# A change to a kernel

A Trainium2 kernel in raw Bass. Each change is traced through the code before it is run; then its result is given, and at the end why.

## The inputs

From the reference program:

~~~python
D_MODEL = 1024
BATCH = 1
SEQ = 256
DEPTH = 2
DEC_BATCH = 1
DEC_SEQ = 256
PAST_LEN = 128
GRID_W = 64
N_HEADS = 8
N_KV_HEADS = 2
HEAD_DIM = 64
ATTN_W = N_HEADS * HEAD_DIM
KV_W = N_KV_HEADS * HEAD_DIM
ROPE_THETA = 10000.0
Q_BLOCK = 128
POOL_WINDOWS = (2, 4, 8, 16)
POOL_GROUP = 64
POOL_W = POOL_GROUP * len(POOL_WINDOWS)
CONV_W = 256
CONV_K = 31
N_BRANCH = 3
PROJ_W = ATTN_W + 2 * KV_W + POOL_W + 2 * CONV_W + N_BRANCH * D_MODEL
D_FF = 2816
N_EXPERTS = 8
TOP_K = 2
D_FF_EXPERT = 1408
N_DENSE = (DEPTH + 1) // 2
N_MOE = DEPTH // 2
ALPHA = (2 * DEPTH) ** 0.25
BETA = (8 * DEPTH) ** -0.25
LN_EPS = 1e-5
RMS_EPS = 1e-6
kernel_name = "hybrid_gated_encoder_two_batches"
~~~

The reference program's inputs, by name, type and shape:

~~~text
x_prompt: float32 [1, 256, 1024]
x_sample: float32 [1, 256, 1024]
w_in: float32 [2, 1024, 4608]
b_gate: float32 [2, 3072]
q_norm_g: float32 [2, 64]
k_norm_g: float32 [2, 64]
w_attn_out: float32 [2, 512, 1024]
w_pool_mix: float32 [2, 4, 64, 64]
pool_scale: float32 [2, 256]
w_pool_out: float32 [2, 256, 1024]
w_dw: float32 [2, 31, 256]
b_dw: float32 [2, 256]
conv_ln_g: float32 [2, 256]
conv_ln_b: float32 [2, 256]
w_conv_out: float32 [2, 256, 1024]
w_out: float32 [2, 1024, 1024]
ln1_g: float32 [2, 1024]
ln1_b: float32 [2, 1024]
w_ff_gate: float32 [1, 1024, 2816]
w_ff_up: float32 [1, 1024, 2816]
w_ff_down: float32 [1, 2816, 1024]
w_router: float32 [1, 1024, 8]
b_router: float32 [1, 8]
w_e_gate: float32 [1, 8, 1024, 1408]
w_e_up: float32 [1, 8, 1024, 1408]
w_e_down: float32 [1, 8, 1408, 1024]
ln2_g: float32 [2, 1024]
ln2_b: float32 [2, 1024]
~~~

## The kernel

This version passes the check below. Parts that the changes do not touch are left out, as marked.

~~~python
from contextlib import ExitStack
import numpy as np
import concourse.bass as bass
from concourse import mybir
F32 = mybir.dt.float32
F32R = mybir.dt.float32r
U32 = mybir.dt.uint32
I32 = mybir.dt.int32
ALU = mybir.AluOpType
ACT = mybir.ActivationFunctionType
AX = mybir.AxisListType
P = 128
DEPTH = 2
NB, SEQ = 2, 256
TOK = NB * SEQ
TT = TOK // P
D = 1024
KD = D // P
HD = 64
POOL_WINDOWS = (2, 4, 8, 16)
CK = 31
CPAD = CK // 2
PPAD = 8
FF = 2816
FT = FF // P
NE = 8
FE = 1408
FET = FE // P
ALPHA = (2 * DEPTH) ** 0.25
# ... lines 30 to 32 left out
CH = 1024
N_PROJ, N_BR, N_OUT, N_GU, N_DN = 36, 8, 8, 2 * FT, FT
M_V, M_POOL, M_CA, M_CB, M_GATE = 5, 6, 8, 10, 12
LAYER_BASE = (0, N_PROJ + N_BR + N_OUT + N_GU + N_DN)
N_DENSE = LAYER_BASE[1] + N_PROJ + N_BR + N_OUT
RAW, SPL = 4, 3
CAP = 256
MAX_ITEMS = 11
N_ROWS = (MAX_ITEMS + 1) * CAP
ECH = 2 * FET + KD
DCH = FET * P
ERING = 10
# ... lines 45 to 48 left out
C_END = 1684
V_QG, V_KG, V_BG, V_PS, V_BDW, V_CG, V_CB, V_DW = 0, 1, 2, 26, 28, 30, 32, 34
V_L1G, V_L1B, V_L2G, V_L2B = 96, 104, 112, 120
# ... lines 52 to 78 left out
        self.eng, self.sem, self.n, self.base = eng, sem, 0, 0
    def turn(self, base):
        self.base, self.n = base, 0
# ... lines 82 to 85 left out
def build_trunk(nc, x0, x1, dense_w, expert_gu, expert_dn, consts, vecs, mix, lnrow, wr, br, xd, yd, y0, y1):
    ctx = ExitStack()
    with ctx:
        def sem(name):
            return ctx.enter_context(nc.semaphore(name))
        top = [16512]
        def at(name, shape, dt, offset=None):
            size = 4 * int(np.prod(shape[1:]))
            size = (size + 31) // 32 * 32
            if offset is None:
                offset = top[0]
                top[0] += size
            return nc.alloc_sbuf_tensor_at(name, shape, dt, offset=offset)
        def here():
            return top[0]
        cst = at("cst", [P, C_END], F32)
# ... lines 102 to 105 left out
        wrt = at("wrt", [P, KD, NE], F32)
        brt = at("brt", [P, NE], F32)
# ... lines 108 to 113 stand in the diff
        o_xth = here()
        xth = at("xth", [P, KD, TOK], F32R)
        xt32 = at("xt32", [P, KD, TOK], F32, o_xth)
        xtl = at("xtl", [P, KD, TOK], F32R)
        raw = at("raw", [P, RAW, CH], F32)
        whi = at("whi", [P, SPL, CH], F32R)
        wlo = at("wlo", [P, SPL, CH], F32R)
        o_m = here()
# ... lines 122 to 136 left out
        o_s = here()
# ... lines 138 to 145 left out
        o_al = here()
# ... lines 147 to 151 left out
        pmh = at("pmh", [P, 2, TOK], F32R)
        CW = SEQ + 2 * CPAD
        hpad = at("hpad", [P, 2, NB, CW], F32)
# ... lines 155 to 167 stand in the diff
        mx8 = at("mx8", [P, TT, NE], F32)
        ix8 = at("ix8", [P, TT, NE], U32)
        ixf = at("ixf", [P, TT, NE], F32)
        pick = at("pick", [P, 2, TT, NE], F32)
        both = at("both", [P, TT, NE], F32)
        mixk = at("mixk", [P, 2, TT], F32)
# ... lines 174 to 179 left out
        rowk = at("rowk", [P, 2, TT], F32)
        ridx = at("ridx", [P, 2, TT], U32)
# ... lines 182 to 189 left out
        eh = at("eh", [P, FET, CAP], F32)
        eb = at("eb", [P, 3, CAP], F32)
        assert here() <= o_m, (here(), o_m)
# ... lines 193 to 201 stand in the diff
        hi_done, lo_done, pe_chunk = sem("hi_done"), sem("lo_done"), sem("pe_chunk")
        act_step, dve_step, pool_step = sem("act_step"), sem("dve_step"), sem("pool_step")
        setup_done = sem("setup_done")
# ... lines 205 to 210 stand in the diff
        pads = sem("pads")
        pool_in, pool_mm, pool_mixed, pool_hi, pool_lo = (sem("pool_in"), sem("pool_mm"), sem("pool_mixed"),
# ... lines 213 to 218 left out
        p_tr, p_ta, p_tb = sem("p_tr"), sem("p_ta"), sem("p_tb")
        pv_mm, att_full, att_hi, att_lo = sem("pv_mm"), sem("att_full"), sem("att_hi"), sem("att_lo")
# ... lines 221 to 227 stand in the diff
        rt_mix = sem("rt_mix")
        zero_set = sem("zero_set")
        scattered = sem("scattered")
        rows_in, rows_tr, xg_a, xg_b = sem("rows_in"), sem("rows_tr"), sem("xg_a"), sem("xg_b")
        in_e = [sem(f"in_e{i}") for i in range(ERING)]
        e_used = sem("e_used")
# ... lines 234 to 250 stand in the diff
            return (4, 5, 6, 7, 0, 1, 2, 3)[TT * c + tt]
        block = ctx.enter_context(nc.Block())
# ... lines 253 to 260 stand in the diff
            sp.dma_start(brt[:, :], br.broadcast_to([P, NE])).then_inc(in_small, 16)
            def ln_rows(n):
                if n > 0:
# ... lines 264 to 272 stand in the diff
            sp.wait_ge(mg_lo, 2 * KD)
            def expert_chunk(e, k):
                if k < 2 * FET:
                    src = expert_gu[bass.ds(e * (2 * FET) + k, 1)].rearrange("o p n -> (o p) n")
                    dst = ring[:, k % ERING, 0:CH]
                else:
                    src = expert_dn[bass.ds(e * KD + (k - 2 * FET), 1)].rearrange("o p n -> (o p) n")
                    dst = ring[:, k % ERING, 0:DCH]
                sp.dma_start(dst, src).then_inc(in_e[k % ERING], 16)
            for k in range(ECH):
                if k >= ERING:
                    sp.wait_ge(e_used, k - ERING + 1)
# ... lines 285 to 287 left out
            sp.wait_ge(rt_tab, 1)
            turns = sp.value_load(tab[0:1, 24:25], min_val=NE, max_val=MAX_ITEMS)
            with sp.Fori(1, turns) as j:
                e = sp.value_load(tab[0:1, bass.ds(j, 1)], min_val=0, max_val=NE - 1)
# ... lines 292 to 302 stand in the diff
            def split(g):
                if g >= N_DENSE:
                    return
                act.wait_ge(in_ring[g % RAW], 16 * (g // RAW + 1))
                if g >= SPL:
                    act.wait_ge(pe_chunk, g - SPL + 1)
                nc.scalar.activation(whi[:, g % SPL, :], raw[:, g % RAW, :], ACT.Copy).then_inc(hi_done, 1)
            def ln_sqrt(n):
                for tt in range(TT):
                    act.wait_ge(ln_mv, TT * n + tt + 1)
# ... lines 313 to 333 stand in the diff
                if m <= 4:
                    nc.scalar.activation(qk[:, m, :], src[:, :], ACT.Copy)
                    if m >= 2:
                        act.wait_ge(rms_ms, 5 * L + m - 1)
                    last = nc.scalar.activation(sq[:, m % 2, :], src[:, :], ACT.Square)
                elif m == M_V:
                    last = nc.scalar.activation(vt[:, :], src[:, :], ACT.Copy)
                elif m < M_CA:
                    act.wait_ge(pads, L + 1)
                    last = nc.scalar.activation(upad[:, m - M_POOL, :, PPAD:PPAD + SEQ], halves(src[:, :]), ACT.Copy)
                elif m < M_CB:
                    last = nc.scalar.activation(hpad[:, m - M_CA, :, CPAD:CPAD + SEQ], halves(src[:, :]), ACT.Copy,
# ... lines 346 to 352 left out
            def side(L, m):
# ... lines 354 to 371 left out
                if s >= 1 and s % 2 == 1 and s // 2 < 8:
# ... lines 373 to 376 left out
                    for q in range(4):
                        a, qt = q // 2, q % 2
                        last = nc.scalar.activation(prob[:, q, :], bank[3 + a][:, qt * SEQ:(qt + 1) * SEQ], ACT.Exp,
                                                    bias=smx[:, 1, q:q + 1], scale=HD ** -0.5,
                                                    accum_out=smx[:, 2, q:q + 1])
                    last.then_inc(sc_exp, 1)
                if s >= 3 and s % 2 == 1 and s // 2 - 1 < 8:
# ... lines 384 to 387 left out
                    nc.scalar.activation(probt[:, 0], bank[5][:, :].rearrange("p (s q) -> p s q", s=2),
                                         ACT.Copy).then_inc(p_ta, 1)
                if s >= 4 and s % 2 == 0 and s // 2 - 2 < 8:
                    u = s // 2 - 2
# ... lines 392 to 399 stand in the diff
                    nc.scalar.activation(atth[:, mt, cols], att32[:, mt, cols], ACT.Copy).then_inc(att_hi, 1)
                if s == 19:
                    act.wait_ge(conv_cent, 2 * L + 2)
                    for ti in range(2):
                        last = nc.scalar.activation(csq[:, ti, :], cv[:, ti, :], ACT.Square)
                    last.then_inc(conv_sq, 1)
                if s == 21:
                    act.wait_ge(conv_var, L + 1)
                    nc.scalar.activation(crs[:, 0, :], bank[4][:, :], ACT.Sqrt, bias=eps[:, 0:1]).then_inc(conv_sd, 1)
                if s == 22:
                    for ti in range(2):
                        act.wait_ge(conv_nrm, 2 * L + ti + 1)
                        step(nc.scalar.activation(cv[:, ti, :], cv[:, ti, :], ACT.Identity,
# ... lines 413 to 428 stand in the diff
                    split(base + m + 2)
                    side(L, m)
                    proj_out(L, m)
                for j in range(N_BR):
# ... lines 433 to 446 stand in the diff
                        act.wait_ge(ff_lo, f - 2)
                    nc.scalar.activation(fb[:, f % 3, :], bank[2 * (f % 2)][:, :], ACT.Tanh,
                                         scale=0.5).then_inc(ff_th, 1)
# ... lines 450 to 459 stand in the diff
            def load_rows(j):
                act.dma_start(rows[:, :, :], xd[bass.ds(j * CAP, CAP)].rearrange("(s p) d -> p s d", p=P)
                              ).then_inc(rows_in, 16)
            def store_rows(j):
                act.dma_start(yd[bass.ds(j * CAP, CAP)].rearrange("(s p) d -> p s d", p=P), yrows[:, :, :]
                              ).then_inc(e_out, 16)
# ... lines 466 to 474 left out
            with act.Fori(0, turns) as j:
# ... lines 476 to 486 left out
                for d in range(KD):
                    act.wait_ge(e_used, j * ECH + (2 * FET + d + 1))
                    nc.scalar.activation(yt[:, d, :], bank[d % 2][:, 0:CAP], ACT.Copy).then_inc(e_yt, 1)
                act.wait_ge(e_yr, j * KD + (KD + 1))
                store_rows(j)
            act.wait_ge(e_out, turns * 16 + 16)
            act.sem_inc(all_stored, 1)
            for tt in range(TT):
# ... lines 495 to 500 stand in the diff
            V = nc.vector
            def lo(g):
                if g >= N_DENSE:
                    return
                dve.wait_ge(hi_done, g + 1)
# ... lines 506 to 539 stand in the diff
                r, x = rms[:, i % 2, :], qk[:, i, :]
                step(V.reciprocal(r, r))
# ... lines 542 to 545 left out
                V.tensor_tensor(x, x, shuf[:, 0, :], ALU.add).then_inc(roped, 1)
            def taps(L):
                for k in range(CK):
                    for ti in range(2):
                        src = hpad[:, ti, :, k:k + SEQ]
# ... lines 551 to 561 left out
            def side(L, m, tap):
# ... lines 563 to 609 left out
                if s == 21:
                    dve.wait_ge(conv_sd, L + 1)
                    step(V.reciprocal(crs[:, 1, :], crs[:, 0, :]))
                    for ti in range(2):
                        V.tensor_tensor(cv[:, ti, :], cv[:, ti, :], crs[:, 1, :], ALU.mult).then_inc(conv_nrm, 1)
                if s == 22:
                    for ti in range(2):
                        dve.wait_ge(conv_z, 2 * L + ti + 1)
                        V.scalar_tensor_tensor(cv[:, ti, :], csq[:, ti, :], 1.0, cv[:, ti, :], ALU.add,
# ... lines 619 to 632 stand in the diff
                for m in range(N_PROJ):
                    lo(base + m + 2)
                    side(L, m, tap)
                for ti in range(2):
                    dve.wait_ge(conv_hi, 2 * L + ti + 1)
                    V.tensor_tensor(cvl[:, ti, :], cv[:, ti, :], cvh[:, ti, :], ALU.subtract).then_inc(conv_lo, 1)
                for j in range(N_BR):
                    lo(base + N_PROJ + j + 2)
                    dve.wait_ge(pe_chunk, base + N_PROJ + j + 1)
                    dve.wait_ge(proj_evac, N_PROJ * (L + 1))
                    if j >= 2:
                        dve.wait_ge(mg_lo, KD * L + j - 1)
                    for i in range(3):
                        ins = V.scalar_tensor_tensor(mrg[:, j % 2, i, :], gates[:, 8 * i + j, :], 1.0,
                                                     bank[3 * (j % 2) + i][:, :], ALU.add, ALU.mult)
# ... lines 648 to 658 stand in the diff
                    dve.wait_ge(ff_th, f + 1)
                    b = fb[:, f % 3, :]
                    step(V.scalar_tensor_tensor(b, b, 1.0, bank[2 * (f % 2)][:, :], ALU.add, ALU.mult))
                    lo(g0 + 2 * f + 3)
                    dve.wait_ge(pe_chunk, g0 + 2 * f + 2)
# ... lines 664 to 679 stand in the diff
                step(V.tensor_tensor(pick[:, k], i8.unsqueeze(1).broadcast_to([P, TT, NE]),
                                     ixf[:, :, k:k + 1].broadcast_to([P, TT, NE]), ALU.is_equal))
            V.tensor_tensor(both[:, :, :], pick[:, 0], pick[:, 1], ALU.add).then_inc(rt_both, 1)
            V.tensor_tensor(etmp[:, 0, :], mx8[:, :, 1], mx8[:, :, 0], ALU.subtract).then_inc(rt_d, 1)
# ... lines 684 to 703 left out
            step(V.tensor_tensor(row[:, :, :], row[:, :, :], pos[:, :, :], ALU.add))
            step(V.tensor_tensor(row[:, :, :], row[:, :, :], e256.unsqueeze(1).broadcast_to([P, TT, NE]), ALU.add))
# ... lines 706 to 712 stand in the diff
            V.tensor_scalar(tabf[:, 24:25], cum[:, 7:8], float(NE), None, ALU.add)
            step(V.tensor_tensor(t48[:, :, :], before.unsqueeze(1).broadcast_to([P, 4, NE]),
# ... lines 715 to 738 left out
            with dve.Fori(0, turns) as j:
# ... lines 740 to 750 left out
                for d in range(KD):
                    dve.wait_ge(e_ytr, j * KD + (d + 1))
                    if d == 0:
                        dve.wait_ge(e_out, 16 * j + 16)
                    V.tensor_copy(yrows[:, :, d * P:(d + 1) * P], bank[2 + d % 2][:, 0:2 * P].rearrange(
                        "p (s n) -> p s n", s=2)).then_inc(e_yr, 1)
# ... lines 757 to 800 stand in the diff
                G.memset(hpad[:, :, :, CPAD + SEQ:CW], 0.0).then_inc(pads, 1)
                if L == 1:
                    affine(1)
                pool.wait_ge(proj_evac, N_PROJ * L + M_CA)
                for ti in range(2):
                    G.tensor_tensor(psa[:, ti, :, 1:PW], upad[:, ti, :, 0:PW - 1], upad[:, ti, :, 1:PW],
                                    ALU.add).then_inc(pool_step, 1)
# ... lines 808 to 817 left out
                for ti in range(2):
                    for h in range(2):
# ... lines 820 to 822 left out
                        src = (psa, psb)[h]
# ... lines 824 to 829 left out
                for j in range(N_BR):
                    pool.wait_ge(br_gated, KD * L + j + 1)
                    m = mrg[:, j % 2]
# ... lines 833 to 893 stand in the diff
                    pe.wait_ge(proj_evac, N_PROJ * L + i + 1)
# ... lines 895 to 898 left out
                if m == 6:
                    pe.wait_ge(proj_evac, N_PROJ * L + M_V + 1)
# ... lines 901 to 964 left out
                    ins.then_inc(conv_var, 1)
# ... lines 966 to 976 stand in the diff
                pe.wait_ge(proj_evac, N_PROJ * (L + 1))
                pe.wait_ge(conv_lo, 2 * (L + 1))
                for j in range(N_BR):
                    g = base + N_PROJ + j
                    pe.wait_ge(lo_done, g + 1)
# ... lines 982 to 984 left out
                    for i, (ah, al, n) in enumerate(((atth, attl, 4), (pmh, pml, 2), (cvh, cvl, 2))):
                        for t in range(n):
                            wh, wl = wtile(g, k)
# ... lines 988 to 990 left out
                    ins.then_inc(pe_chunk, 1)
# ... lines 992 to 994 left out
                token_rows(base + N_PROJ + N_BR, N_OUT // 2, xth, xtl, merged)
# ... lines 996 to 1019 stand in the diff
            ins.then_inc(rt_logit, 1)
# ... lines 1021 to 1095 left out
    parts = np.split(w, 8, axis=axis)
# ... lines 1097 to 1104 left out
    for L in range(DEPTH):
# ... lines 1106 to 1123 left out
    for L in range(DEPTH):
# ... lines 1125 to 1136 left out
    ins = {
        "x0": a["x_prompt"], "x1": a["x_sample"], "dense_w": dense, "expert_gu": np.concatenate(gus),
        "expert_dn": np.concatenate(dns), "consts": shape_constants(), "vecs": vecs, "mix": mix, "lnrow": lnrow,
        "wr": a["w_router"], "br": a["b_router"],
    }
    ins = {k: np.ascontiguousarray(v) for k, v in ins.items()}
# ... lines 1143 to 1145 left out
    xd = nc.dram_tensor("item_rows", (N_ROWS, D), F32, kind="Internal").ap()
    yd = nc.dram_tensor("item_results", (N_ROWS, D), F32, kind="Internal").ap()
    y0 = nc.dram_tensor("y0", (1, SEQ, D), F32, kind="ExternalOutput").ap()
    y1 = nc.dram_tensor("y1", (1, SEQ, D), F32, kind="ExternalOutput").ap()
    build_trunk(nc, xd=xd, yd=yd, y0=y0, y1=y1, **aps)
    r = run_bass_kernel_spmd(nc, [ins], core_ids=[0])
    return r.results[0]["y0"], r.results[0]["y1"]
~~~

## The check

Each version is built for the chip and then run in the instruction-level simulator with its race detector on. The run must end, and the outputs must be finite and agree with the reference within bounds. A version can fail by a data race, a semaphore race, a deadlock, NaN or inf, wrong values, a read of memory that it has not written, or a refusal by the build. The simulator fills memory that was never written with NaN and refuses most reads of bytes that still belong to an earlier tile.

## Change 1, to the kernel above

~~~diff
--- before.py
+++ after.py
@@ -108,6 +108,7 @@
         stats = at("stats", [P, TT, 2, 6], F32)
         mv = at("mv", [P, TT, 2], F32)
         rstd = at("rstd", [P, TT], F32)
+        nmr = at("nmr", [P, TT], F32)
         smx = at("smx", [P, 4, 4], F32)
         lngb = at("lngb", [P, 2, D], F32)
         X = at("X", [P, TT, D], F32)
@@ -155,13 +156,14 @@
         o_cl = here()
         cv = at("cv", [P, 2, TOK], F32)
         cvl = at("cvl", [P, 2, TOK], F32R, o_cl)
+        o_cvh = here()
         cvh = at("cvh", [P, 2, TOK], F32R)
         assert here() <= nc.sbuf_usable_end, here()
-        xs = at("xs", [P, 2, TOK], F32, o_s)
+        xs = at("xs", [P, 4, SEQ], F32, o_s)
         hh = at("hh", [P, FT, TOK], F32R, o_m)
         hl = at("hl", [P, FT, TOK], F32R, o_m + FT * 2048)
         fb = at("fb", [P, 3, TOK], F32, o_m + 2 * FT * 2048)
-        assert o_m + 2 * FT * 2048 + 6144 <= here()
+        assert o_m + 2 * FT * 2048 + 6144 <= o_cvh
         top[0] = o_m
         ring = at("ring", [P, ERING, DCH], F32)
         lg = at("lg", [P, TT, NE], F32)
@@ -193,9 +195,10 @@
         yt = at("yt", [P, KD, CAP], F32, o_xth)
         yrows = at("yrows", [P, 2, D], F32, o_xth + 8192)
         yg = at("yg", [P, 2, TT, D], F32, o_m)
-        zero = at("zero", [P, 2048], F32, o_al)
+        zero = at("zero", [P, D], F32, o_cvh)
         bank = [ctx.enter_context(nc.psum_tensor(f"bank{i}", [P, 512], F32)) for i in range(8)]
-        in_x = sem("in_x")
+        in_x = [sem(f"in_x{b}") for b in range(NB)]
+        in_cst = sem("in_cst")
         in_small = sem("in_small")
         in_ln = sem("in_ln")
         in_ring = [sem(f"in_raw{i}") for i in range(RAW)]
@@ -205,6 +208,7 @@
         ln_mv, ln_sd, ln_norm = sem("ln_mv"), sem("ln_sd"), sem("ln_norm")
         xt_tr, xs_full, xt_hi, xt_lo = sem("xt_tr"), sem("xs_full"), sem("xt_hi"), sem("xt_lo")
         x_affine = sem("x_affine")
+        rows_mm = sem("rows_mm")
         proj_evac = sem("proj_evac")
         rms_ms, rms_sd, roped = sem("rms_ms"), sem("rms_sd"), sem("roped")
         v_tr, v_tok = sem("v_tr"), sem("v_tok")
@@ -221,7 +225,10 @@
         br_gated, br_sum, mg_hi, mg_lo = sem("br_gated"), sem("br_sum"), sem("mg_hi"), sem("mg_lo")
         z_done = sem("z_done")
         ff_th, ff_h, ff_hi, ff_lo = sem("ff_th"), sem("ff_h"), sem("ff_hi"), sem("ff_lo")
-        xt_full = sem("xt_full")
+        xt_full_a, xt_full_b = sem("xt_full_a"), sem("xt_full_b")
+        rt_row = sem("rt_row")
+        x_scaled = sem("x_scaled")
+        out_norm, out_pool = sem("out_norm"), sem("out_pool")
         zeroed, rt_logit, rt_both, rt_cnt, rt_e, rt_tab = (sem("zeroed"), sem("rt_logit"), sem("rt_both"),
                                                           sem("rt_cnt"), sem("rt_e"), sem("rt_tab"))
         rt_d = sem("rt_d")
@@ -234,17 +241,27 @@
         e_th, e_h, e_yt, e_ytr, e_yr, e_out = (sem("e_th"), sem("e_h"), sem("e_yt"), sem("e_ytr"), sem("e_yr"),
                                                sem("e_out"))
         all_stored = sem("all_stored")
-        gathered = sem("gathered")
+        gathered = [sem(f"gathered{tt}") for tt in range(TT)]
         out_done = sem("out_done")
         y_ready = sem("y_ready")
         ident = cst[:, C_ID:C_ID + P]
+        zero2 = zero[:, :].unsqueeze(1).broadcast_to([P, 2, D])
         cos2 = cst[:, C_COS:C_COS + SEQ].unsqueeze(1).broadcast_to([P, NB, SEQ])
         sin2 = cst[:, C_SIN:C_SIN + SEQ].unsqueeze(1).broadcast_to([P, NB, SEQ])
         def halves(ap):
             return ap.rearrange("p (b t) -> p b t", b=NB)
         def vcol(layer, c):
             return vec[:, layer, c:c + 1]
-        n_xt = [8 * i for i in range(5)]
+        xt_banks = ((0, 1, 2, 3, 4, 5, 6, 7), (6, 7, 0, 1, 2, 3, 4, 5), (4, 5, 6, 7, 0, 1, 2, 3),
+                    (6, 7, 0, 1, 2, 3, 4, 5))
+        def xt_bank(n, h, k):
+            return bank[xt_banks[n][4 * h + k // 2]][:, (k % 2) * SEQ:(k % 2 + 1) * SEQ]
+        def n_tr(n, h, k):
+            return 8 * n + 4 * h + k // 2 + 1
+        def n_lo(n, h=1, k=KD - 1):
+            return 16 * n + KD * h + k + 1
+        def n_hi(n, h, k):
+            return KD * h + k + 1 if n == 0 else 16 + 8 * (n - 1) + 4 * h + k // 2 + 1
         def out_bank(c, tt, per):
             if per == N_OUT // 2:
                 return (6, 7, 0, 1, 2, 3, 4, 5)[TT * c + tt]
@@ -253,8 +270,12 @@
         @block.sync
         def _(sp):
             for b, src in ((0, x0), (1, x1)):
-                sp.dma_start(X[:, 2 * b:2 * b + 2, :], src.rearrange("o (t p) d -> p (o t) d", p=P)).then_inc(in_x, 16)
-            sp.dma_start(cst[:, :], consts).then_inc(in_small, 16)
+                sp.dma_start(X[:, 2 * b:2 * b + 2, :], src.rearrange("o (t p) d -> p (o t) d", p=P)
+                             ).then_inc(in_x[b], 16)
+                if b == 0:
+                    sp.dma_start(cst[:, :], consts).then_inc(in_cst, 16)
+            for g in range(RAW):
+                sp.dma_start(raw[:, g, :], dense_w[g]).then_inc(in_ring[g], 16)
             sp.dma_start(vec[:, :, :], vecs).then_inc(in_small, 16)
             sp.dma_start(mixw[:, :, :, :], mix).then_inc(in_small, 16)
             sp.dma_start(wrt[:, :, :], wr.rearrange("o (k p) e -> p (o k) e", p=P)).then_inc(in_small, 16)
@@ -264,9 +285,8 @@
                     sp.wait_ge(x_affine, TT * n)
                 sp.dma_start(lngb[:, :, :], lnrow[n:n + 1].broadcast_to([P, 2, D])).then_inc(in_ln, 16)
             ln_at = {LAYER_BASE[0] + 40: 0, LAYER_BASE[0] + 100: 1, LAYER_BASE[1] + 40: 2}
-            for g in range(N_DENSE):
-                if g >= RAW:
-                    sp.wait_ge(lo_done, g - RAW + 1)
+            for g in range(RAW, N_DENSE):
+                sp.wait_ge(lo_done, g - RAW + 1)
                 sp.dma_start(raw[:, g % RAW, :], dense_w[g]).then_inc(in_ring[g % RAW], 16)
                 if g in ln_at:
                     ln_rows(ln_at[g])
@@ -292,11 +312,14 @@
                 for k in range(ECH):
                     sp.wait_ge(e_used, j * ECH + (k - ERING + 1))
                     expert_chunk(e, k)
-            sp.wait_ge(y_ready, 2)
-            sp.dma_start(y0.rearrange("o (t p) d -> p (o t) d", p=P), X[:, 0:2, :]).then_inc(out_done, 16)
-            sp.wait_ge(y_ready, 4)
-            sp.dma_start(y1.rearrange("o (t p) d -> p (o t) d", p=P), X[:, 2:4, :]).then_inc(out_done, 16)
-            sp.wait_ge(out_done, 32)
+            for tt in (2, 3, 0, 1):
+                if tt < 2:
+                    sp.wait_ge(out_pool, tt + 1)
+                else:
+                    sp.wait_ge(y_ready, tt - 1)
+                dst = (y0, y1)[tt // 2]
+                sp.dma_start(dst[0, (tt % 2) * P:(tt % 2 + 1) * P, :], X[:, tt, :]).then_inc(out_done, 16)
+            sp.wait_ge(out_done, 16 * TT)
         @block.scalar
         def _(act):
             step = Step(act, act_step)
@@ -313,21 +336,26 @@
                     nc.scalar.activation(rstd[:, tt:tt + 1], mv[:, tt, 1:2], ACT.Sqrt,
                                          bias=eps[:, 0:1]).then_inc(ln_sd, 1)
             def xt_evac(n, layer, gcol, bcol):
-                for k in range(KD):
-                    act.wait_ge(xt_tr, n_xt[n] + k + 1)
-                    if n == 3:
-                        nc.scalar.activation(xt32[:, k, :], bank[k][:, :], ACT.Identity, scale=vcol(layer, gcol + k),
-                                             bias=vcol(layer, bcol + k)).then_inc(xt_full, 1)
-                        continue
-                    if k >= 2:
-                        act.wait_ge(xt_lo, n_xt[n] + k - 1)
-                    if n == 0:
-                        nc.scalar.activation(xs[:, k % 2, :], bank[k][:, :], ACT.Copy).then_inc(xs_full, 1)
-                    else:
-                        nc.scalar.activation(xs[:, k % 2, :], bank[k][:, :], ACT.Identity, scale=vcol(layer, gcol + k),
-                                             bias=vcol(layer, bcol + k)).then_inc(xs_full, 1)
-                    act.wait_ge(xs_full, n_xt[n] + k + 1)
-                    nc.scalar.activation(xth[:, k, :], xs[:, k % 2, :], ACT.Copy).then_inc(xt_hi, 1)
+                for h in range(2):
+                    for k in range(KD):
+                        act.wait_ge(xt_tr, n_tr(n, h, k))
+                        src, cols, i = xt_bank(n, h, k), slice(h * SEQ, (h + 1) * SEQ), KD * h + k
+                        if n == 0:
+                            nc.scalar.activation(xth[:, k, cols], src, ACT.Copy).then_inc(xt_hi, 1)
+                            continue
+                        gain, bias = vcol(layer, gcol + k), vcol(layer, bcol + k)
+                        if n == 3:
+                            if k % 2 == 0:
+                                nc.scalar.activation(xt32[:, k, cols], src, ACT.Identity, scale=gain,
+                                                     bias=bias).then_inc(xt_full_a, 1)
+                            continue
+                        if i >= 4:
+                            act.wait_ge(xt_lo, 16 * n + i - 3)
+                        nc.scalar.activation(xs[:, i % 4, :], src, ACT.Identity, scale=gain,
+                                             bias=bias).then_inc(xs_full, 1)
+                        if k % 2 == 0:
+                            act.wait_ge(xs_full, 16 * (n - 1) + i + 1)
+                            nc.scalar.activation(xth[:, k, cols], xs[:, i % 4, :], ACT.Copy).then_inc(xt_hi, 1)
             def proj_out(L, m):
                 act.wait_ge(pe_chunk, LAYER_BASE[L] + m + 1)
                 src = bank[m % 3]
@@ -392,8 +420,6 @@
                     b, mt = u // 4, u % 4
                     act.wait_ge(pv_mm, 8 * L + u + 1)
                     cols = slice(b * SEQ, (b + 1) * SEQ)
-                    if L == 0 and u == 0:
-                        act.wait_ge(e_out, 16)
                     nc.scalar.activation(att32[:, mt, cols], bank[7][:, 0:SEQ], ACT.Copy,
                                          scale=0.5).then_inc(att_full, 1)
                     act.wait_ge(att_full, 8 * L + u + 1)
@@ -413,16 +439,16 @@
                                                   scale=hvec[:, L, 26 + ti:27 + ti], bias=hvec[:, L, 28 + ti:29 + ti]))
                         nc.scalar.activation(csq[:, ti, :], cv[:, ti, :], ACT.Tanh, scale=2.0).then_inc(conv_z, 1)
                 if s == 23:
+                    if L == 1:
+                        act.wait_ge(e_out, 16)
                     for ti in range(2):
                         act.wait_ge(conv_act, 2 * L + ti + 1)
                         nc.scalar.activation(cvh[:, ti, :], cv[:, ti, :], ACT.Copy).then_inc(conv_hi, 1)
-            act.wait_ge(zero_set, 1)
-            act.dma_start(yd[NE * CAP:(NE + 1) * CAP].rearrange("(p s) d -> p (s d)", p=P), zero[:, :]).then_inc(e_out, 16)
-            act.wait_ge(in_small, 80)
-            act.wait_ge(setup_done, 1)
             xt_evac(0, 0, 0, 0)
             split(0)
             split(1)
+            act.wait_ge(in_small, 64)
+            act.wait_ge(setup_done, 1)
             for L in range(DEPTH):
                 base = LAYER_BASE[L]
                 for m in range(N_PROJ):
@@ -433,14 +459,19 @@
                     split(base + N_PROJ + j + 2)
                     act.wait_ge(br_sum, KD * L + j + 1)
                     nc.scalar.activation(xth[:, j, :], mrg[:, j % 2, 0, :], ACT.Copy).then_inc(mg_hi, 1)
-                for j in range(N_OUT):
+                for j in range(N_OUT - 1):
                     split(base + N_PROJ + N_BR + j + 2)
                 ln_sqrt(2 * L)
                 xt_evac(2 * L + 1, L, V_L1G, V_L1B)
                 if L == 1:
                     break
                 g0 = base + N_PROJ + N_BR + N_OUT
+                split(g0 + 1)
                 for f in range(FT):
+                    if f == FT // 2:
+                        act.wait_ge(zero_set, 1)
+                        act.dma_start(yd[NE * CAP:(NE + 1) * CAP].rearrange("(p s) d -> p s d", p=P), zero2
+                                      ).then_inc(e_out, 16)
                     split(g0 + 2 * f + 2)
                     act.wait_ge(pe_chunk, g0 + 2 * f + 1)
                     if f >= 3:
@@ -450,10 +481,11 @@
                     split(g0 + 2 * f + 3)
                     act.wait_ge(ff_h, f + 1)
                     nc.scalar.activation(hh[:, f, :], fb[:, f % 3, :], ACT.Copy).then_inc(ff_hi, 1)
-                for k in range(N_DN):
+                for k in range(N_DN - 1):
                     split(g0 + N_GU + k + 2)
                 ln_sqrt(1)
                 xt_evac(2, L, V_L2G, V_L2B)
+                split(LAYER_BASE[1] + 1)
             act.wait_ge(rt_d, 1)
             nc.scalar.activation(etmp[:, 1, :], etmp[:, 0, :], ACT.Exp).then_inc(rt_e, 1)
             act.wait_ge(scattered, 16 * 2 * TT)
@@ -495,6 +527,10 @@
                 act.wait_ge(ln_mv, 3 * TT + tt + 1)
                 nc.scalar.activation(rstd[:, tt:tt + 1], mv[:, tt, 1:2], ACT.Sqrt,
                                      bias=eps[:, 0:1]).then_inc(ln_sd, 1)
+                if tt < 2:
+                    act.wait_ge(out_norm, tt + 1)
+                    nc.scalar.activation(X[:, tt, :], X[:, tt, :], ACT.Identity, scale=rstd[:, tt:tt + 1],
+                                         bias=nmr[:, tt:tt + 1]).then_inc(ln_norm, 1)
         @block.vector
         def _(dve):
             step = Step(dve, dve_step)
@@ -506,34 +542,47 @@
                 V.tensor_tensor(wlo[:, g % SPL, :], raw[:, g % RAW, :], whi[:, g % SPL, :],
                                 ALU.subtract).then_inc(lo_done, 1)
             def xt_low(n):
-                for k in range(KD):
-                    dve.wait_ge(xt_hi, n_xt[n] + k + 1)
-                    V.tensor_tensor(xtl[:, k, :], xs[:, k % 2, :], xth[:, k, :], ALU.subtract).then_inc(xt_lo, 1)
-            def layer_norm(n):
+                for h in range(2):
+                    for k in range(KD):
+                        cols, i = slice(h * SEQ, (h + 1) * SEQ), KD * h + k
+                        src = xt_bank(n, h, k) if n == 0 else xs[:, i % 4, :]
+                        if n > 0 and k % 2 == 1:
+                            dve.wait_ge(xs_full, 16 * (n - 1) + i + 1)
+                            step(V.tensor_copy(xth[:, k, cols], src))
+                        else:
+                            dve.wait_ge(xt_hi, n_hi(n, h, k))
+                        V.tensor_tensor(xtl[:, k, cols], src, xth[:, k, cols], ALU.subtract).then_inc(xt_lo, 1)
+            def out_rows(n, base, per, n_first):
+                for i in range(per):
+                    lo(base + i + 2)
+                dve.wait_ge(pe_chunk, base + per)
+                if n_first:
+                    dve.wait_ge(x_affine, n_first)
+                def residual(c, tt):
+                    cols = slice(c * 512, (c + 1) * 512)
+                    return V.scalar_tensor_tensor(X[:, tt, cols], X[:, tt, cols], ALPHA,
+                                                  bank[out_bank(c, tt, per)][:, :], ALU.mult, ALU.add)
                 for tt in range(TT):
-                    V.bn_stats(stats[:, tt, 0, :], X[:, tt, 0:512])
+                    ins = residual(0, tt)
+                step(ins)
+                lo(base + per + 2)
+                for tt in range(TT):
+                    ins = V.bn_stats(stats[:, tt, 0, :], X[:, tt, 0:512])
+                step(ins)
+                for i in range(1, per - 1):
+                    lo(base + per + i + 2)
+                for tt in range(TT):
+                    if tt < TT - 1:
+                        dve.wait_ge(rows_mm, (TT - 1) * n + tt + 1)
+                    else:
+                        dve.wait_ge(pe_chunk, base + 2 * per)
+                    step(residual(1, tt))
                     step(V.bn_stats(stats[:, tt, 1, :], X[:, tt, 512:1024]))
                     V.bn_aggr(mv[:, tt, :], stats[:, tt, :, :]).then_inc(ln_mv, 1)
-                for tt in range(TT):
                     dve.wait_ge(ln_sd, TT * n + tt + 1)
                     step(V.reciprocal(rstd[:, tt:tt + 1], rstd[:, tt:tt + 1]))
                     V.tensor_scalar(X[:, tt, :], X[:, tt, :], mv[:, tt, 0:1], rstd[:, tt:tt + 1],
                                     ALU.subtract, ALU.mult).then_inc(ln_norm, 1)
-            def out_rows(base, per, n_first):
-                for c in range(2):
-                    for i in range(per):
-                        lo(base + c * per + i + 2)
-                    dve.wait_ge(pe_chunk, base + (c + 1) * per)
-                    if n_first:
-                        dve.wait_ge(x_affine, n_first)
-                    for tt in range(TT):
-                        cols = slice(c * 512, (c + 1) * 512)
-                        ins = V.scalar_tensor_tensor(X[:, tt, cols], X[:, tt, cols], ALPHA,
-                                                     bank[out_bank(c, tt, per)][:, :], ALU.mult, ALU.add)
-                    ins.then_inc(z_done, 1)
-                dve.wait_ge(z_done, z_base[0] + 2)
-                z_base[0] += 2
-            z_base = [0]
             def rope(L, i):
                 dve.wait_ge(rms_sd, 5 * L + i + 1)
                 g = vcol(L, V_KG if i == 4 else V_QG)
@@ -619,14 +668,14 @@
                                                ALU.mult).then_inc(conv_act, 1)
             V.memset(eps[:, 0:1], LN_EPS)
             V.memset(eps[:, 1:2], RMS_EPS)
-            dve.wait_ge(in_small, 80)
+            xt_low(0)
+            lo(0)
+            lo(1)
+            dve.wait_ge(in_small, 64)
             for L in range(DEPTH):
                 V.tensor_scalar(hvec[:, L, 0:26], vec[:, L, V_BG:V_BG + 26], 0.5, None, ALU.mult)
                 step(V.tensor_scalar(hvec[:, L, 26:30], vec[:, L, V_CG:V_CG + 4], 0.25, None, ALU.mult))
             V.tensor_scalar(hvec[:, :, 30:32], hvec[:, :, 0:2], 1.0, None, ALU.mult).then_inc(setup_done, 1)
-            xt_low(0)
-            lo(0)
-            lo(1)
             for L in range(DEPTH):
                 base = LAYER_BASE[L]
                 tap = taps(L)
@@ -648,11 +697,11 @@
                     ins.then_inc(br_gated, 1)
                     dve.wait_ge(mg_hi, KD * L + j + 1)
                     V.tensor_tensor(xtl[:, j, :], mrg[:, j % 2, 0, :], xth[:, j, :], ALU.subtract).then_inc(mg_lo, 1)
-                out_rows(base + N_PROJ + N_BR, N_OUT // 2, 2 * TT * L)
-                layer_norm(2 * L)
+                out_rows(2 * L, base + N_PROJ + N_BR, N_OUT // 2, 2 * TT * L)
                 if L == 1:
                     break
                 xt_low(1)
+                lo(base + N_PROJ + N_BR + N_OUT + 1)
                 g0 = base + N_PROJ + N_BR + N_OUT
                 for f in range(FT):
                     lo(g0 + 2 * f + 2)
@@ -664,16 +713,24 @@
                     V.scalar_tensor_tensor(b, b, 0.5, bank[2 * (f % 2) + 1][:, :], ALU.mult, ALU.mult).then_inc(ff_h, 1)
                     dve.wait_ge(ff_hi, f + 1)
                     V.tensor_tensor(hl[:, f, :], b, hh[:, f, :], ALU.subtract).then_inc(ff_lo, 1)
-                out_rows(g0 + N_GU, N_DN // 2, TT)
-                layer_norm(1)
+                out_rows(1, g0 + N_GU, N_DN // 2, TT)
                 xt_low(2)
+                lo(LAYER_BASE[1] + 1)
+            for h in range(2):
+                for k in range(1, KD, 2):
+                    dve.wait_ge(xt_tr, n_tr(3, h, k))
+                    V.tensor_scalar(xt32[:, k, h * SEQ:(h + 1) * SEQ], xt_bank(3, h, k), vcol(1, V_L1G + k),
+                                    vcol(1, V_L1B + k), ALU.mult, ALU.add).then_inc(xt_full_b, 1)
             dve.wait_ge(rt_logit, 1)
             b0 = bank[0]
             step(V.tensor_tensor(lg[:, :, :], brt[:, :].unsqueeze(1).broadcast_to([P, TT, NE]),
                                  b0[:, 0:TT * NE].rearrange("p (t e) -> p t e", t=TT), ALU.add))
             for tt in range(TT):
-                step(V.max(mx8[:, tt, :], lg[:, tt, :]))
-                step(V.max_index(ix8[:, tt, :], mx8[:, tt, :], lg[:, tt, :]))
+                ins = V.max(mx8[:, tt, :], lg[:, tt, :])
+            step(ins)
+            for tt in range(TT):
+                ins = V.max_index(ix8[:, tt, :], mx8[:, tt, :], lg[:, tt, :])
+            step(ins)
             step(V.tensor_copy(ixf[:, :, :], ix8[:, :, :]))
             i8 = cst[:, C_I8:C_I8 + 8]
             for k in range(2):
@@ -706,7 +763,7 @@
             for k in range(2):
                 step(V.tensor_tensor(rtmp[:, :, :], row[:, :, :], pick[:, k], ALU.mult))
                 step(V.tensor_reduce(rowk[:, k, :], rtmp[:, :, :], AX.X, ALU.add))
-            step(V.tensor_copy(ridx[:, :, :], rowk[:, :, :]))
+            V.tensor_copy(ridx[:, :, :], rowk[:, :, :]).then_inc(rt_row, 1)
             step(V.memset(tabf[:, :], 0.0))
             V.tensor_copy(tabf[:, 0:8], i8)
             V.tensor_copy(tabf[:, 12:20], n0)
@@ -757,44 +814,48 @@
             final = sem("final_step")
             fin = Step(dve, final)
             dve.wait_ge(rt_mix, 1)
+            dve.wait_ge(in_ln, 64)
+            gain, bias = lngb[:, 0, :], lngb[:, 1, :]
             for tt in range(TT):
-                dve.wait_ge(gathered, 16 * 2 * TT)
-                fin(V.tensor_scalar(yg[:, 0, tt, :], yg[:, 0, tt, :], mixk[:, 0, tt:tt + 1], None, ALU.mult))
-                fin(V.scalar_tensor_tensor(yg[:, 0, tt, :], yg[:, 1, tt, :], mixk[:, 1, tt:tt + 1], yg[:, 0, tt, :],
-                                           ALU.mult, ALU.add))
-                fin(V.scalar_tensor_tensor(X[:, tt, :], X[:, tt, :], ALPHA, yg[:, 0, tt, :], ALU.mult, ALU.add))
+                x, std = X[:, tt, :], rstd[:, tt:tt + 1]
+                dve.wait_ge(x_scaled, tt + 1)
+                dve.wait_ge(gathered[tt], 32)
+                for k in range(2):
+                    fin(V.scalar_tensor_tensor(x, yg[:, k, tt, :], mixk[:, k, tt:tt + 1], x, ALU.mult, ALU.add))
                 V.bn_stats(stats[:, tt, 0, :], X[:, tt, 0:512])
                 fin(V.bn_stats(stats[:, tt, 1, :], X[:, tt, 512:1024]))
                 V.bn_aggr(mv[:, tt, :], stats[:, tt, :, :]).then_inc(ln_mv, 1)
-            dve.wait_ge(in_ln, 64)
-            for tt in range(TT):
                 dve.wait_ge(ln_sd, 3 * TT + tt + 1)
-                fin(V.reciprocal(rstd[:, tt:tt + 1], rstd[:, tt:tt + 1]))
-                fin(V.tensor_scalar(X[:, tt, :], X[:, tt, :], mv[:, tt, 0:1], rstd[:, tt:tt + 1], ALU.subtract,
-                                    ALU.mult))
-                fin(V.tensor_tensor(X[:, tt, :], X[:, tt, :], lngb[:, 0, :], ALU.mult))
-                V.tensor_tensor(X[:, tt, :], X[:, tt, :], lngb[:, 1, :], ALU.add).then_inc(y_ready, 1)
+                fin(V.reciprocal(std, std))
+                if tt < 2:
+                    V.scalar_tensor_tensor(nmr[:, tt:tt + 1], mv[:, tt, 0:1], -1.0, std, ALU.mult,
+                                           ALU.mult).then_inc(out_norm, 1)
+                else:
+                    fin(V.scalar_tensor_tensor(x, x, mv[:, tt, 0:1], gain, ALU.subtract, ALU.mult))
+                    V.scalar_tensor_tensor(x, x, std, bias, ALU.mult, ALU.add).then_inc(y_ready, 1)
         @block.gpsimd
         def _(pool):
             G = nc.gpsimd
             step = Step(pool, pool_step)
-            G.memset(zero[:, :], 0.0).then_inc(zero_set, 1)
-            pool.wait_ge(zero_set, 1)
-            for i in range(N_ROWS // 256):
-                pool.dma_start(xd[i * 256:(i + 1) * 256].rearrange("(p s) d -> p (s d)", p=P),
-                               zero[:, :]).then_inc(zeroed, 16)
-            for i in range(NE + 1, N_ROWS // 256):
-                pool.dma_start(yd[i * 256:(i + 1) * 256].rearrange("(p s) d -> p (s d)", p=P),
-                               zero[:, :]).then_inc(zeroed, 16)
-            pool.wait_ge(zeroed, 16 * (N_ROWS // 128 - NE - 1))
+            def zero_fill(L):
+                g0 = LAYER_BASE[L] + N_PROJ + N_BR + N_OUT
+                pool.wait_ge(pe_chunk, g0)
+                G.memset(zero[:, :], 0.0).then_inc(zero_set, 1)
+                pool.wait_ge(zero_set, 1)
+                parts = [(xd, i) for i in range(N_ROWS // 256)] + [(yd, i) for i in range(NE + 1, N_ROWS // 256)]
+                for n, (dst, i) in enumerate(parts):
+                    pool.wait_ge(pe_chunk, g0 + 2 + 3 * n)
+                    pool.dma_start(dst[i * 256:(i + 1) * 256].rearrange("(p s) d -> p s d", p=P),
+                                   zero2).then_inc(zeroed, 16)
+                pool.wait_ge(zeroed, 16 * len(parts))
             def affine(n):
                 pool.wait_ge(in_ln, 16 * (n + 1))
                 for tt in range(TT):
-                    pool.wait_ge(xt_tr, n_xt[n + 1] + KD)
+                    pool.wait_ge(xt_tr, n_tr(n + 1, tt // 2, KD - 1))
                     step(G.tensor_tensor(X[:, tt, :], X[:, tt, :], lngb[:, 0, :], ALU.mult))
                     G.tensor_tensor(X[:, tt, :], X[:, tt, :], lngb[:, 1, :], ALU.add).then_inc(x_affine, 1)
             for L in range(DEPTH):
-                pool.wait_ge(xt_lo, n_xt[2 * L] + KD)
+                pool.wait_ge(xt_lo, n_lo(2 * L))
                 for lo_, hi_ in ((0, PPAD), (PPAD + SEQ, PW)):
                     G.memset(upad[:, :, :, lo_:hi_], 0.0)
                 G.memset(hpad[:, :, :, 0:CPAD], 0.0)
@@ -833,61 +894,87 @@
                     step(G.tensor_tensor(m[:, 0, :], m[:, 0, :], m[:, 1, :], ALU.add))
                     G.tensor_tensor(m[:, 0, :], m[:, 0, :], m[:, 2, :], ALU.add).then_inc(br_sum, 1)
                 affine(2 * L)
-            pool.wait_ge(rt_tab, 1)
+                if L == 0:
+                    zero_fill(L)
+            pool.wait_ge(rt_row, 1)
             pool.wait_ge(x_affine, 3 * TT)
             for tt in range(TT):
                 for k in range(2):
                     pool.indirect_dma_start(out=xd, out_offset=bass.IndirectOffsetOnAxis(
                         ap=ridx[:, k, tt:tt + 1], axis=0), in_=X[:, tt, :], in_offset=None).then_inc(scattered, 16)
+            pool.wait_ge(scattered, 16 * 2 * TT)
+            for tt in range(TT):
+                G.tensor_scalar(X[:, tt, :], X[:, tt, :], ALPHA, None, ALU.mult).then_inc(x_scaled, 1)
             pool.wait_ge(all_stored, 1)
             for tt in range(TT):
                 for k in range(2):
                     pool.indirect_dma_start(out=yg[:, k, tt, :], out_offset=None, in_=yd,
                                             in_offset=bass.IndirectOffsetOnAxis(ap=ridx[:, k, tt:tt + 1], axis=0)
-                                            ).then_inc(gathered, 16)
+                                            ).then_inc(gathered[tt], 16)
+            pool.wait_ge(in_ln, 64)
+            for tt in range(2):
+                pool.wait_ge(ln_norm, 3 * TT + tt + 1)
+                step(G.tensor_tensor(X[:, tt, :], X[:, tt, :], lngb[:, 0, :], ALU.mult))
+                G.tensor_tensor(X[:, tt, :], X[:, tt, :], lngb[:, 1, :], ALU.add).then_inc(out_pool, 1)
         @block.tensor
         def _(pe):
             mm = nc.tensor.matmul
             def transposes(n):
                 if n == 0:
-                    pe.wait_ge(in_x, 32)
-                    pe.wait_ge(in_small, 80)
-                else:
-                    pe.wait_ge(ln_norm, TT * n)
-                for k in range(KD):
-                    for tt in range(TT):
-                        last = nc.tensor.transpose(bank[k][:, tt * P:(tt + 1) * P], X[:, tt, k * P:(k + 1) * P], ident)
-                    last.then_inc(xt_tr, 1)
+                    pe.wait_ge(in_cst, 16)
+                for h in range(2):
+                    if n == 0:
+                        pe.wait_ge(in_x[h], 16)
+                    else:
+                        pe.wait_ge(ln_norm, TT * (n - 1) + 2 * h + 2)
+                    for k in range(KD):
+                        for t in range(2):
+                            last = nc.tensor.transpose(xt_bank(n, h, k)[:, t * P:(t + 1) * P],
+                                                       X[:, 2 * h + t, k * P:(k + 1) * P], ident)
+                        if k % 2 == 1:
+                            last.then_inc(xt_tr, 1)
             def three(out, wh, wl, xh, xl, first, last):
                 mm(out, wh, xh, start=first, stop=False)
                 mm(out, wh, xl, start=False, stop=False)
                 return mm(out, wl, xh, start=False, stop=last)
             def wtile(g, k):
                 return whi[:, g % SPL, k * P:(k + 1) * P], wlo[:, g % SPL, k * P:(k + 1) * P]
-            def features(g, out):
+            def features(g, out, first=None):
                 pe.wait_ge(lo_done, g + 1)
                 for k in range(KD):
+                    if first is not None:
+                        pe.wait_ge(xt_lo, n_lo(first, 1, max(k, 1)))
                     wh, wl = wtile(g, k)
                     ins = three(out, wh, wl, xth[:, k, :], xtl[:, k, :], k == 0, k == KD - 1)
                 ins.then_inc(pe_chunk, 1)
             def token_rows(base, per, ah, al, ready):
+                def tile(c, i, kk, tt):
+                    g, k = base + c * per + i, 2 * i + kk
+                    wh = whi[:, g % SPL, kk * 512:(kk + 1) * 512]
+                    wl = wlo[:, g % SPL, kk * 512:(kk + 1) * 512]
+                    out = bank[out_bank(c, tt, per)][:, :]
+                    t = slice(tt * P, (tt + 1) * P)
+                    mm(out, ah[:, k, t], wh, start=(k == 0), stop=False)
+                    mm(out, ah[:, k, t], wl, start=False, stop=False)
+                    return mm(out, al[:, k, t], wh, start=False, stop=(k == 2 * per - 1))
                 for c in range(2):
-                    for i in range(per):
-                        g = base + c * per + i
-                        pe.wait_ge(lo_done, g + 1)
+                    for i in range(per if c == 0 else per - 2):
+                        pe.wait_ge(lo_done, base + c * per + i + 1)
                         for kk in range(2):
-                            k = 2 * i + kk
                             if c == 0:
-                                ready(k)
-                            wh = whi[:, g % SPL, kk * 512:(kk + 1) * 512]
-                            wl = wlo[:, g % SPL, kk * 512:(kk + 1) * 512]
+                                ready(2 * i + kk)
                             for tt in range(TT):
-                                out = bank[out_bank(c, tt, per)][:, :]
-                                t = slice(tt * P, (tt + 1) * P)
-                                mm(out, ah[:, k, t], wh, start=(k == 0), stop=False)
-                                mm(out, ah[:, k, t], wl, start=False, stop=False)
-                                ins = mm(out, al[:, k, t], wh, start=False, stop=(k == 2 * per - 1))
+                                ins = tile(c, i, kk, tt)
                         ins.then_inc(pe_chunk, 1)
+                pe.wait_ge(lo_done, base + 2 * per)
+                for tt in range(TT):
+                    for i in (per - 2, per - 1):
+                        for kk in range(2):
+                            ins = tile(1, i, kk, tt)
+                        if tt == TT - 1:
+                            ins.then_inc(pe_chunk, 1)
+                    if tt < TT - 1:
+                        ins.then_inc(rows_mm, 1)
             def side(L, m):
                 if 1 <= m <= 5:
                     i = m - 1
@@ -966,11 +1053,10 @@
             transposes(0)
             for L in range(DEPTH):
                 base = LAYER_BASE[L]
-                pe.wait_ge(xt_lo, n_xt[2 * L] + KD)
                 for m in range(N_PROJ):
                     if m >= 3:
                         pe.wait_ge(proj_evac, N_PROJ * L + m - 2)
-                    features(base + m, bank[m % 3][:, :])
+                    features(base + m, bank[m % 3][:, :], 2 * L if m == 0 else None)
                     side(L, m)
                 pe.wait_ge(att_lo, 8 * (L + 1))
                 pe.wait_ge(pool_lo, 2 * (L + 1))
@@ -996,24 +1082,20 @@
                 if L == 1:
                     break
                 transposes(1)
-                pe.wait_ge(xt_lo, n_xt[1] + KD)
                 g0 = base + N_PROJ + N_BR + N_OUT
                 for f in range(FT):
                     if f >= 2:
                         pe.wait_ge(ff_h, f - 1)
-                    features(g0 + 2 * f, bank[2 * (f % 2)][:, :])
+                    features(g0 + 2 * f, bank[2 * (f % 2)][:, :], 1 if f == 0 else None)
                     features(g0 + 2 * f + 1, bank[2 * (f % 2) + 1][:, :])
                 def hidden(k):
                     pe.wait_ge(ff_lo, k + 1)
                 token_rows(g0 + N_GU, N_DN // 2, hh, hl, hidden)
                 transposes(2)
-            pe.wait_ge(ln_norm, 3 * TT)
-            for k in range(KD):
-                for tt in range(TT):
-                    last = nc.tensor.transpose(bank[k][:, tt * P:(tt + 1) * P], X[:, tt, k * P:(k + 1) * P], ident)
-                last.then_inc(xt_tr, 1)
-            pe.wait_ge(xt_full, KD)
+            transposes(3)
             for tt in range(TT):
+                pe.wait_ge(xt_full_a, 4 * (tt // 2) + 4)
+                pe.wait_ge(xt_full_b, 4 * (tt // 2) + 4)
                 for k in range(KD):
                     ins = mm(bank[0][:, tt * NE:(tt + 1) * NE], xt32[:, k, tt * P:(tt + 1) * P], wrt[:, k, :],
                              start=(k == 0), stop=(k == KD - 1))
~~~

### Trace

1. Hunks in order.
- SBUF: `nmr` added; `xs` becomes [P,4,SEQ] at `o_s`; `zero` becomes [P,D] at `o_cvh`; the `fb` assert tightens.
- Semaphores: `in_x[b]`, `in_cst`, `rows_mm`, `xt_full_a/b`, `rt_row`, `x_scaled`, `out_norm`, `out_pool`, `gathered[tt]`.
- Helpers: `xt_banks`, `n_tr`, `n_lo`, `n_hi`, `zero2`.
- SP: load order, `raw` prefill, four output DMAs.
- ACT: half-tile `xt_evac`, later zero DMA, moved `split`s, final normalisation of tiles 0 and 1.
- DVE: `xt_low`, `out_rows` merged with the norm, odd `xt32`, batched `max`, new tail.
- Pool: `zero_fill`, early scatter, `ALPHA` scaling, final affine.
- PE: half transposes, reordered `token_rows` tail, per-k waits, router waits.

2. Input loads. `in_small` keeps vec, mixw, wrt and brt: 4 x 16 = 64, matching both waits. Does any reader lose its order? PE waits `in_cst` before using `ident`; DVE reads of `cst` follow `xt_hi`, hence `xt_tr`, hence `in_cst`. PE now reads `mixw` and `wrt` without its own `in_small` wait, but `side` waits `proj_evac`, which ACT raises only after `act.wait_ge(in_small, 64)`. The prefill covers g = 0..3 and the loop starts at RAW. Closed.

3. Transpose counters. There are 8 increments per n, at odd k. `n_tr(0,0,1)` = 1, `n_tr(1,1,7)` = 16, `n_tr(3,1,7)` = 32. `xt_hi` gets 16 for n=0 and 8 for n=1 and 2: `n_hi(1,0,0)` = 17, `n_hi(2,1,6)` = 32. `xs_full` gets 16 each for n=1 and 2, and the waits use `16*(n-1)+i+1`. `xt_lo` reaches 48, and `n_lo(2)` = 48. Slot i%4 is reused after `16*n+i-3`, which is exactly the release of i-4. All agree.

4. Who writes `xth`? For n=1 and 2, ACT writes even k after its own `xs_full`; DVE writes odd k through `step(V.tensor_copy(...))` and then subtracts. PE reads only after `xt_lo`, raised after both kinds. The F32R outputs of DVE already exist (`wlo`, `xtl`), and the low part is taken from the actual stored high part.

5. PSUM reuse against PE. n=1, h=0 uses banks 6,7,0,1, the c=0 output banks, all read before the first `ln_norm`. h=1 uses 2..5 after `ln_norm` 4. n=2 uses 4..7 then 0..3, matching `out_bank` at per=11. n=3 repeats n=1. Does `features` overwrite an unread bank? For n=2, bank 0 holds h=1, k=0 and 1; the first matmul waits `n_lo(2,1,1)` = 42, so both are out. For n=1, bank 0 holds h=0 data, already out. For n=0 bank 0 is drained likewise. By the end of the first `features`, every `xt_lo` has been met. Router bank 0 holds n=3, h=0, k=4 and 5; tt=0 waits both fulls at 4, i.e. all of h=0. Both k halves of a bank are written before the odd-k increment, so PE never writes a bank being evacuated.

6. Do ACT and DVE share a bank? At n=0, DVE reads bank 0 columns 0:256 after `xt_hi` 1 while ACT may read columns 256:512. At n=3, even k goes to ACT and odd k to DVE from the same bank, both released by one `xt_tr`. The Trainium skill's PSUM page says overlapping reads by two engines in one bank and quadrant collide on silicon, with wrong reads. The bytes are disjoint and nothing writes, so no memory value is unordered; whether the simulator's detector counts a read against a read as a conflict is not shown. This stays open as the main risk.

7. Tail of `token_rows`, L=0: base 44, per 4. Chunks 48 and 49 increment normally; 50 and 51 run tile by tile. Each of tiles 0..2 raises `rows_mm` after its last matmul, and tile 3 raises `pe_chunk` to 51 and 52. DVE waits 3n+tt+1: 1,2,3 for n=0, 4..6 for n=1, 7..9 for n=2. PE has moved to another bank by each read.

8. Can the split ring deadlock? ACT splits 46..52 before `ln_sqrt`; split(52) needs `pe_chunk` 50, reached after chunk 49. Chunks 50, 51, 52 use slots 2, 0, 1, so nothing is overwritten. split(53) needs 51 and now comes after `xt_evac`. DVE does lo 46..49, the c=0 residuals, lo(50), then lo(51) and lo(52); PE's tail needs `lo_done` 52, met by lo(51). FFN: base 96, per 11; ACT stops at split(118), and split(119) follows n=2. No cycle.

9. Norm inside `out_rows`: residual 1 steps, `bn_stats` steps, `bn_aggr` raises `ln_mv`, ACT writes `rstd`, DVE waits `ln_sd`. PE's half waits are `ln_norm` 2,4 / 6,8 / 10,12. Pool's `affine` on tiles 0 and 1 starts after h=0's transposes while DVE works on tiles 2 and 3: disjoint rows. `x_affine` 4 and 8 are raised before zero filling or at L=1's start.

10. `zero`: 1024 x 4 = 4096 bytes, the size of `cvh`. Pool's memset waits `pe_chunk` 52, past every `cvh` reader. The assert keeps `fb` below it; its numeric total needs left-out allocations. Parts: 12 + 3 = 15; the last wait is 52+2+42 = 96, reached when the FFN gate/up chunks end. ACT waits `zero_set` at f=11, which only needs 52. Is `cvh` rewritten early at L=1? ACT waits `e_out` 16 for its DMA; Pool waits `zeroed` 240 before raising `pads` 2, which ACT awaits earlier. Ordered.

11. `xs` keeps 4096 bytes. For n=2 its writes follow `xt_tr`, after PE finished `hh/hl`; L=1's attention buffers follow `xt_lo`. No overlap is unordered.

12. Router and scatter: `max` for four tiles then one step, since DVE runs in order; `max_index` likewise. `ridx` raises `rt_row` before Pool reads it. Scatter total is 2 x 4 x 16 = 128; Pool waits it before scaling X in place, so no DMA reads scaled rows.

13. Output. DVE waits `x_scaled` and `gathered[tt]` 32 (both gathers), adds two weighted rows, and takes statistics. Tiles 0 and 1: `fin` completes the reciprocal, `nmr` = -mean*rstd, ACT applies rstd*x+nmr, and Pool waits `ln_norm` 13, 14. Tiles 2 and 3: (x-mean)*gain, then *rstd+bias. The algebra is the same as before. SP waits `y_ready` 1,2 and `out_pool` 1,2; `out_done` is 64. Scalars are [P,1] fp32 and Pool touches SBUF only: legal.

14. Every count closes. The riskiest new access against a writer is `features` overwriting transpose bank 0, closed by `pe.wait_ge(xt_lo, n_lo(first, 1, max(k, 1)))`. The open risk is step 6's read-read bank sharing; the unseen assert total is smaller. The forecast is a pass, with B as the alternative.

Verdict before the run: it passes the check (chance of passing: 70 in 100).

### Result

The version failed with a data race.

~~~text
PsumBankConflict: PSUM bank conflict (core 0): DVE READ(bank0) and the earlier Activation READ(bank0) both use PSUM bank 0, partitions 0-31, and nothing orders them: the earlier instruction is Activation instruction #2 and engine DVE is only synchronized with Activation instructions through #1.
Prior Instruction I-876 : ACT Activation wait:S[xt_tr]>=1 out=[dt.float32r@xth_63_set+512:[[4096, 128], [1, 256]]] in=[dt.float32@bank0_set+256:[[512, 128], [1, 256]], 0, 1, 0] func=ActivationFunctionType.Copy  update:S[xt_hi]++1
Current Instruction I-2358 : DVE TensorTensor wait:S[xt_hi]>=1 out=[dt.float32r@xtl_65_set:[[4096, 128], [1, 256]]] in=[dt.float32@bank0_set:[[512, 128], [1, 256]], dt.float32r@xth_63_set:[[4096, 128], [1, 256]]] op=AluOpType.subtract  update:S[xt_lo]++1
~~~

## Trying a fix

Step 6 found this: DVE I-2358 reads `bank0` columns 0:256 at `xt_hi` 1, unordered with ACT I-876, instruction #2, on columns 256:512. `n_hi` must cover both halves; the n=3 even/odd split needs whole banks per engine, which keeps both engines working.

~~~diff
--- before.py
+++ after.py
@@ -262,5 +262,5 @@
             return 16 * n + KD * h + k + 1
         def n_hi(n, h, k):
-            return KD * h + k + 1 if n == 0 else 16 + 8 * (n - 1) + 4 * h + k // 2 + 1
+            return KD * h + 2 * (k // 2) + 2 if n == 0 else 16 + 8 * (n - 1) + 4 * h + k // 2 + 1
         def out_bank(c, tt, per):
             if per == N_OUT // 2:
@@ -346,5 +346,5 @@
                         gain, bias = vcol(layer, gcol + k), vcol(layer, bcol + k)
                         if n == 3:
-                            if k % 2 == 0:
+                            if k // 2 % 2 == 0:
                                 nc.scalar.activation(xt32[:, k, cols], src, ACT.Identity, scale=gain,
                                                      bias=bias).then_inc(xt_full_a, 1)
@@ -718,5 +718,5 @@
                 lo(LAYER_BASE[1] + 1)
             for h in range(2):
-                for k in range(1, KD, 2):
+                for k in (2, 3, 6, 7):
                     dve.wait_ge(xt_tr, n_tr(3, h, k))
                     V.tensor_scalar(xt32[:, k, h * SEQ:(h + 1) * SEQ], xt_bank(3, h, k), vcol(1, V_L1G + k),
~~~

At n=0 the waits become 2, 2, 4, 4 up to 16, so both ACT reads of a bank precede DVE's; ACT waits on no `xt_lo` there, so no cycle forms. At n=3 ACT takes k 0, 1, 4, 5 and DVE 2, 3, 6, 7, in separate banks. Each still raises its semaphore four times per half, so the router waits of 4 and 8 hold. The remaining risk is a later fault that this early stop hid. Chance of passing: 77 in 100.

The patched version passed the check.

The pass confirms that the unordered read at n = 0 is gone. The patch cures that fault: ACT finishes a bank before DVE reads it, while DVE still reads PSUM directly. It gives up the overlap of DVE's first half with ACT's second half inside one bank. The n = 3 hunk mends the same slip, but no run tested it alone, and the patched version was not run on a chip.

## Why change 1 failed

The deciding rule is on the Trainium skill's PSUM page: engines are kept apart per bank and 32-partition quadrant, reads against reads and disjoint columns included. Before the change DVE took its operand from `xs` in SBUF, so ACT alone read the transpose banks.

A chip would be exposed too: the page measures `PSUM_COLLISION` and wrong data for ScalarE against VectorE reads that overlap in time. This kernel was not run on one.

The trace in hindsight. Step 6 found both places, n = 0 and n = 3, and cited the page that forbids them, then discounted them while leaving them open as the main risk: "The bytes are disjoint and nothing writes, so no memory value is unordered". That judged by bytes, whereas the cited page judges by bank and quadrant and says colliding reads return wrong data. The printed lines sufficed: DVE waits `n_hi(0, 0, 0)` = 1, while ACT's k = 1 copy needs only `n_tr(0, 0, 1)` = 1, so the two reads are unordered.

Step 14 kept this as an open risk and still forecast a pass. Step 5 covered PE against the evacuating engines only. The other counts recheck: `n_lo(2)` = 48, 15 zero-fill parts, a last wait of 96. In the patched version each n = 3 bank is read by one engine.

To carry over. When a change splits PSUM evacuation between ScalarE and VectorE, list the engine of every access by bank and quadrant and require an order between two engines that touch the same bank and quadrant, even for two reads of disjoint columns.
